# Re-blocking of the attention value product: key tiles split as the first 16 tokens plus two full 128-token tiles, with zero-padded operands for the first 16 keys

A Trainium2 kernel in Tile, reviewed for correctness before it was run.

## The reference

~~~python
import jax, jax.numpy as jnp
from jax import lax
import numpy as np
D_MODEL = 2048
BATCH = 1
SEQ = 256
DEPTH = 1
N_META = 16
EPS = 1e-6
GDN_QK_HEADS = 16
GDN_V_HEADS = 32
GDN_HEAD_DIM = 128
GDN_CONV = 4
GDN_CHUNK = 64
ATT_HEADS = 16
ATT_KV_HEADS = 2
ATT_HEAD_DIM = 128
IDX_HEADS = 16
IDX_HEAD_DIM = 128
TOPK_MAX = 256
Q_BLOCK = 128
NEG = -1e30
ROPE_THETA = 500000.0
ROPE_FRACTION = 4
D_FF = 3 * D_MODEL
FFN_CONV = 3
GDN_QK_W = GDN_QK_HEADS * GDN_HEAD_DIM
GDN_V_W = GDN_V_HEADS * GDN_HEAD_DIM
GDN_CONV_W = 2 * GDN_QK_W + GDN_V_W
ATT_Q_W = ATT_HEADS * ATT_HEAD_DIM
ATT_KV_W = ATT_KV_HEADS * ATT_HEAD_DIM
IDX_Q_W = IDX_HEADS * IDX_HEAD_DIM
IN_SPLITS = (GDN_QK_W, GDN_QK_W, GDN_V_W,
             GDN_V_W, GDN_V_HEADS, GDN_V_HEADS,
             ATT_Q_W, ATT_KV_W, ATT_KV_W,
             IDX_Q_W, IDX_HEAD_DIM, IDX_HEADS,
             D_MODEL, D_MODEL)
D_IN = sum(IN_SPLITS)
kernel_name = 'hybrid_gdn_dsa_gated_block'
def rmsnorm(x, g):
    xf = x.astype(jnp.float32)
    y = xf * lax.rsqrt(jnp.mean(xf * xf, axis=-1, keepdims=True) + EPS)
    return (y * g.astype(jnp.float32)).astype(x.dtype)
def l2norm(x):
    return x * lax.rsqrt(jnp.sum(x * x, axis=-1, keepdims=True) + EPS)
def causal_dwconv(x, w):
    K = w.shape[0]
    L = x.shape[1]
    xp = jnp.pad(x, ((0, 0), (K - 1, 0), (0, 0)))
    y = xp[:, 0:L] * w[0]
    for j in range(1, K):
        y = y + xp[:, j:j + L] * w[j]
    return y
def partial_rope(x, pos):
    r = x.shape[-1] // ROPE_FRACTION
    half = r // 2
    inv = ROPE_THETA ** (-jnp.arange(half, dtype=jnp.float32) / half)
    ang = pos.astype(jnp.float32)[:, None] * inv[None, :]
    cos = jnp.cos(ang)[None, :, None, :]
    sin = jnp.sin(ang)[None, :, None, :]
    xr = x[..., :r].astype(jnp.float32)
    x1, x2 = xr[..., :half], xr[..., half:]
    rot = jnp.concatenate([x1 * cos - x2 * sin, x2 * cos + x1 * sin], axis=-1)
    return jnp.concatenate([rot.astype(x.dtype), x[..., r:]], axis=-1)
def gated_deltanet(q, k, v, z, b, a, conv_w, a_log, dt_bias, norm_g):
    f32 = jnp.float32
    B, L, _ = q.shape
    H, Dh, C = GDN_V_HEADS, GDN_HEAD_DIM, GDN_CHUNK
    qkv = jax.nn.silu(causal_dwconv(jnp.concatenate([q, k, v], axis=-1), conv_w)).astype(f32)
    q, k, v = jnp.split(qkv, [GDN_QK_W, 2 * GDN_QK_W], axis=-1)
    rep = GDN_V_HEADS // GDN_QK_HEADS
    q = jnp.repeat(l2norm(q.reshape(B, L, GDN_QK_HEADS, Dh)), rep, axis=2) * (Dh ** -0.5)
    k = jnp.repeat(l2norm(k.reshape(B, L, GDN_QK_HEADS, Dh)), rep, axis=2)
    v = v.reshape(B, L, H, Dh)
    beta = jax.nn.sigmoid(b.astype(f32))
    g = -jnp.exp(a_log.astype(f32)) * jax.nn.softplus(a.astype(f32) + dt_bias.astype(f32))
    lead = (-N_META) % C
    tail = (-(lead + L)) % C
    n = (lead + L + tail) // C
    def to_chunks(t):
        t = jnp.pad(t, ((0, 0), (lead, tail)) + ((0, 0),) * (t.ndim - 2))
        t = t.reshape((B, n, C) + t.shape[2:])
        return jnp.moveaxis(t, (1, 3), (0, 2))
    incl = jnp.tril(jnp.ones((C, C), dtype=bool))
    strict = jnp.tril(jnp.ones((C, C), dtype=bool), -1)
    eye = jnp.eye(C, dtype=f32)
    def step(S, inp):
        qc, kc, vc, bc, gc = inp
        G = jnp.cumsum(gc, axis=-1)
        diff = G[..., :, None] - G[..., None, :]
        decay = jnp.where(incl, jnp.exp(jnp.where(incl, diff, 0.0)), 0.0)
        kk = jnp.einsum('bhid,bhjd->bhij', kc, kc)
        lower = jnp.where(strict, bc[..., :, None] * kk * decay, 0.0)
        rhs = jnp.concatenate([vc * bc[..., None], kc * (bc * jnp.exp(G))[..., None]], axis=-1)
        sol = lax.linalg.triangular_solve(eye + lower, rhs, left_side=True, lower=True)
        u, w = sol[..., :Dh], sol[..., Dh:]
        v_new = u - jnp.einsum('bhck,bhkv->bhcv', w, S)
        attn = jnp.where(incl, jnp.einsum('bhid,bhjd->bhij', qc, kc) * decay, 0.0)
        o = (jnp.einsum('bhck,bhkv->bhcv', qc * jnp.exp(G)[..., None], S)
             + jnp.einsum('bhij,bhjv->bhiv', attn, v_new))
        G_last = G[..., -1:]
        S = (S * jnp.exp(G_last)[..., None]
             + jnp.einsum('bhck,bhcv->bhkv', kc * jnp.exp(G_last - G)[..., None], v_new))
        return S, o
    S0 = jnp.zeros((B, H, Dh, Dh), f32)
    _, o = lax.scan(step, S0, (to_chunks(q), to_chunks(k), to_chunks(v),
                               to_chunks(beta), to_chunks(g)))
    o = jnp.moveaxis(o, (0, 2), (1, 3)).reshape(B, n * C, H, Dh)[:, lead:lead + L]
    o = rmsnorm(o, norm_g) * jax.nn.silu(z.astype(f32).reshape(B, L, H, Dh))
    return o.reshape(B, L, GDN_V_W).astype(z.dtype)
def dsa_attention(q, k, v, iq, ik, iw, pos):
    f32 = jnp.float32
    B, L, _ = q.shape
    topk = min(TOPK_MAX, L // 4)
    q = partial_rope(q.reshape(B, L, ATT_HEADS, ATT_HEAD_DIM), pos)
    k = partial_rope(k.reshape(B, L, ATT_KV_HEADS, ATT_HEAD_DIM), pos)
    v = v.reshape(B, L, ATT_KV_HEADS, ATT_HEAD_DIM)
    iq = partial_rope(iq.reshape(B, L, IDX_HEADS, IDX_HEAD_DIM), pos)
    ik = partial_rope(ik.reshape(B, L, 1, IDX_HEAD_DIM), pos)[:, :, 0]
    iw = iw.astype(f32) * ((IDX_HEADS ** -0.5) * (IDX_HEAD_DIM ** -0.5))
    nb = -(-L // Q_BLOCK)
    Lp = nb * Q_BLOCK
    group = ATT_HEADS // ATT_KV_HEADS
    key_pos = jnp.arange(L, dtype=jnp.int32)
    def to_blocks(t):
        t = jnp.pad(t, ((0, 0), (0, Lp - L)) + ((0, 0),) * (t.ndim - 2))
        t = t.reshape((B, nb, Q_BLOCK) + t.shape[2:])
        return jnp.moveaxis(t, 1, 0)
    def attend(inp):
        qb, iqb, iwb, start = inp
        t = start + jnp.arange(Q_BLOCK, dtype=jnp.int32)
        visible = key_pos[None, :] <= t[:, None]
        logits = jnp.einsum('bqhd,bsd->bqhs', iqb, ik, preferred_element_type=f32)
        score = jnp.einsum('bqhs,bqh->bqs', jax.nn.relu(logits), iwb)
        score = jnp.where(visible[None], score, NEG)
        _, idx = lax.top_k(score, topk)
        valid = idx <= t[None, :, None]
        ksel = jax.vmap(lambda kk, ii: kk[ii])(k, idx)
        vsel = jax.vmap(lambda vv, ii: vv[ii])(v, idx)
        qg = qb.reshape(B, Q_BLOCK, ATT_KV_HEADS, group, ATT_HEAD_DIM)
        s = jnp.einsum('bqgrd,bqkgd->bqgrk', qg, ksel, preferred_element_type=f32) * (ATT_HEAD_DIM ** -0.5)
        s = jnp.where(valid[:, :, None, None, :], s, NEG)
        p = jax.nn.softmax(s, axis=-1)
        o = jnp.einsum('bqgrk,bqkgd->bqgrd', p.astype(vsel.dtype), vsel)
        return o.reshape(B, Q_BLOCK, ATT_Q_W)
    starts = jnp.arange(nb, dtype=jnp.int32) * Q_BLOCK
    out = lax.map(attend, (to_blocks(q), to_blocks(iq), to_blocks(iw), starts))
    return jnp.moveaxis(out, 0, 1).reshape(B, Lp, ATT_Q_W)[:, :L]
def setup_inputs(seed: int = 0) -> dict:
    key = jax.random.key(seed)
    ks = jax.random.split(key, 18)
    f32 = jnp.float32
    def nrm(k, shape, scale):
        return jax.random.normal(k, shape, f32) * scale
    def gain(k, shape):
        return 1.0 + 0.05 * jax.random.normal(k, shape, f32)
    last_tap = (jnp.arange(FFN_CONV) == FFN_CONV - 1).astype(f32)[:, None]
    return {
        'x': nrm(ks[0], (BATCH, SEQ, D_MODEL), 1.0),
        'meta_tokens': nrm(ks[1], (N_META, D_MODEL), 1.0),
        'mix_pre_g': gain(ks[2], (DEPTH, D_MODEL)),
        'w_in': nrm(ks[3], (DEPTH, D_MODEL, D_IN), D_MODEL ** -0.5),
        'gdn_conv_w': nrm(ks[4], (DEPTH, GDN_CONV, GDN_CONV_W), GDN_CONV ** -0.5),
        'gdn_a_log': jnp.log(jax.random.uniform(ks[5], (DEPTH, GDN_V_HEADS), f32, 1.0, 16.0)),
        'gdn_dt_bias': nrm(ks[6], (DEPTH, GDN_V_HEADS), 0.1),
        'gdn_norm_g': gain(ks[7], (DEPTH, GDN_HEAD_DIM)),
        'w_branch_gdn': nrm(ks[8], (DEPTH, GDN_V_W, D_MODEL), GDN_V_W ** -0.5),
        'w_branch_att': nrm(ks[9], (DEPTH, ATT_Q_W, D_MODEL), ATT_Q_W ** -0.5),
        'w_out': nrm(ks[10], (DEPTH, D_MODEL, D_MODEL), D_MODEL ** -0.5),
        'mix_post_g': gain(ks[11], (DEPTH, D_MODEL)),
        'ffn_pre_g': gain(ks[12], (DEPTH, D_MODEL)),
        'w_up': nrm(ks[13], (DEPTH, D_MODEL, 2 * D_FF), D_MODEL ** -0.5),
        'ffn_conv_w': nrm(ks[14], (DEPTH, FFN_CONV, 2 * D_FF), 0.3) + last_tap,
        'ffn_conv_b': nrm(ks[15], (DEPTH, 2 * D_FF), 0.02),
        'w_down': nrm(ks[16], (DEPTH, D_FF, D_MODEL), D_FF ** -0.5),
        'ffn_post_g': gain(ks[17], (DEPTH, D_MODEL)),
    }
def reference(x, meta_tokens, mix_pre_g, w_in, gdn_conv_w, gdn_a_log, gdn_dt_bias, gdn_norm_g,
              w_branch_gdn, w_branch_att, w_out, mix_post_g, ffn_pre_g, w_up, ffn_conv_w,
              ffn_conv_b, w_down, ffn_post_g):
    B = x.shape[0]
    meta = jnp.broadcast_to(meta_tokens.astype(x.dtype)[None], (B, N_META, D_MODEL))
    h = jnp.concatenate([meta, x], axis=1)
    L = h.shape[1]
    pos = jnp.arange(L, dtype=jnp.int32)
    split_at = np.cumsum(IN_SPLITS)[:-1].tolist()
    for i in range(DEPTH):
        u = rmsnorm(h, mix_pre_g[i])
        (gq, gk, gv, gz, gb, ga, aq, ak, av, iq, ik, iw, gate_gdn, gate_att) = jnp.split(
            u @ w_in[i], split_at, axis=-1)
        y_gdn = gated_deltanet(gq, gk, gv, gz, gb, ga, gdn_conv_w[i], gdn_a_log[i],
                               gdn_dt_bias[i], gdn_norm_g[i]) @ w_branch_gdn[i]
        y_att = dsa_attention(aq, ak, av, iq, ik, iw, pos) @ w_branch_att[i]
        merged = jax.nn.sigmoid(gate_gdn) * y_gdn + jax.nn.sigmoid(gate_att) * y_att
        h = h + rmsnorm(merged @ w_out[i], mix_post_g[i])
        u = rmsnorm(h, ffn_pre_g[i])
        up = causal_dwconv(u @ w_up[i], ffn_conv_w[i]) + ffn_conv_b[i]
        gate, val = jnp.split(up, 2, axis=-1)
        h = h + rmsnorm((jax.nn.silu(gate) * val) @ w_down[i], ffn_post_g[i])
    return h[:, N_META:]
_drawn_inputs = setup_inputs
def setup_inputs(seed=0):
    import zlib
    import numpy as np
    out = dict(_drawn_inputs(seed))
    spreads = {}
    factors = {'gdn_dt_bias': 3.502, 'ffn_conv_b': 3.934}
    for name, (base, spread) in spreads.items():
        noise = np.random.default_rng([zlib.crc32(name.encode()), seed]).standard_normal(out[name].shape)
        drawn = base * np.exp(spread * noise) if base else spread * noise
        out[name] = __import__('jax').numpy.asarray(drawn.astype(out[name].dtype))
    for name, factor in factors.items():
        out[name] = (out[name] * factor).astype(out[name].dtype)
    return out
~~~

## The kernel before

This version passed the check below.

Parts that the change does not touch are left out, as marked.

~~~python
import math
from contextlib import ExitStack
import numpy as np
import concourse.bass as bass
from concourse import mybir
F = mybir.dt.float32
FR = mybir.dt.float32r
AF = mybir.ActivationFunctionType
OP = mybir.AluOpType
AX = mybir.AxisListType
P = 128
L = 272
Q0 = 14
NQ = L - Q0
D = 2048
KT = D // P
DH = 128
NEG = -1e30
TAKEN = -3.0e38
FIRST = 3.0e38
TOPK = min(256, L // 4)
LNEXP = "natural_log_exp_and_others"
_C = dict(gq=0, gk=2048, gv=4096, gz=8192, gb=12288, ga=12320, aq=12352, ak=14400, av=14656,
# ... lines 24 to 31 left out
W_IN = _w_in_units()
# ... lines 33 to 40 left out
UNITS = W_IN + [("batt", c) for c in range(16)] + [("bgdn", (c, h)) for c in range(16) for h in range(2)]
UNITS += [("wout", c) for c in range(16)] + _ffn_units()
GROUPS = {0: 3, UNITS.index(("batt", 0)): 2, UNITS.index(("wout", 0)): 2, UNITS.index(("ug", 0)): 2}
_K, _nk = {}, 0
for _n, _w in (("ident", 128), ("suf", 128), ("bd", 128), ("rc", L), ("rs", L), ("sp", 16), ("lnd", 1)):
    _K[_n] = slice(_nk, _nk + _w)
    _nk += _w
# ... lines 48 to 52 left out
def _constants():
    k = np.zeros((P, _nk), np.float32)
    i = np.arange(P)
    k[:, _K["ident"]] = i[:, None] == i[None, :]
    k[:, _K["suf"]] = i[:, None] > i[None, :]
    k[:, _K["bd"]] = np.repeat(i[:, None] // 32 == np.arange(4)[None, :], 32, axis=1)
# ... lines 59 to 69 left out
class Stream:
    RAW, HI, LO = 3, 5, 4
    def __init__(self, tc, ctx, w):
# ... lines 73 to 79 left out
        self.raw = ctx.enter_context(tc.tile_pool(name="wraw", bufs=self.RAW))
        self.hi_p = ctx.enter_context(tc.tile_pool(name="whi", bufs=self.HI))
        self.lo_p = ctx.enter_context(tc.tile_pool(name="wlo", bufs=self.LO))
        self.t, self.h, self.p = {}, {}, {}
        self.loaded = self.rounded = self.made = 0
    def load(self, upto):
        while self.loaded < min(upto, len(UNITS)):
            u = self.loaded
            self.t[u] = self.raw.tile([P, KT, P], F, name="wraw", tag="wraw")
            self.nc.sync.dma_start(out=self.t[u], in_=self.w[u])
            self.loaded += 1
    def load_rows(self, u, a, b):
        if not a:
            self.t[u] = self.raw.tile([P, KT, P], F, name="wraw", tag="wraw")
            self.loaded += 1
        self.nc.sync.dma_start(out=self.t[u][:, a:b, :], in_=self.w[u, :, a:b, :])
    def split_rows(self, s, a, b):
        if not a:
            self.p[s] = [p.tile([P, 8, P], FR, name=n, tag=n) for p, n in ((self.hi_p, "whi"), (self.lo_p, "wlo"))]
# ... lines 99 to 102 left out
        self.nc.scalar.activation(hi, src, AF.Copy)
        self.nc.vector.tensor_tensor(out=lo, in0=src, in1=hi.bitcast(F), op=OP.subtract)
    def part(self, s):
        u, h = self.order[s]
        return self.t[u][:, 8 * h:8 * h + 8, :]
    def round(self, upto):
        while self.rounded < min(upto, self.n):
            s = self.rounded
            self.h[s] = self.hi_p.tile([P, 8, P], FR, name="whi", tag="whi")
            self.nc.scalar.activation(self.h[s], self.part(s), AF.Copy)
            self.rounded += 1
    def rest(self, upto):
        while self.made < min(upto, self.n):
            s = self.made
            hi = self.h.pop(s)
            lo = self.lo_p.tile([P, 8, P], FR, name="wlo", tag="wlo")
            self.nc.vector.tensor_tensor(out=lo, in0=self.part(s), in1=hi.bitcast(F), op=OP.subtract)
            self.p[s] = (hi, lo)
            u, h = self.order[s]
# ... lines 122 to 128 left out
EV, PE = 0, 1
class Background:
    def __init__(self, most):
        self.q, self.most = [], most
    def add(self, g, phase=EV, post=False):
        self.q.append([g, phase, post])
    def tick(self, phase):
# ... lines 136 to 154 left out
def build(tc, x, w, cst, prm, out):
    nc = tc.nc
    with ExitStack() as ctx:
        ctx.enter_context(tc.manual_schedule())
        pool = lambda c, n, b, **k: c.enter_context(tc.tile_pool(name=n, bufs=b, **k))
# ... lines 160 to 163 left out
        S = Stream(tc, ctx, w)
        rows = pool(ctx, "rows", 60)
        def R(name, dt=F):
            return rows.tile([P, L], dt, name=name, tag="r")
        def BP(name="bp"):
            return psb.tile([P, 512], F, name=name, tag="bp")
        def MM(o, l, r, start=True, stop=True):
            nc.tensor.matmul(o, lhsT=l, rhs=r, start=start, stop=stop)
        def TT(o, a, b, op, eng=None):
            (eng or nc.vector).tensor_tensor(out=o, in0=a, in1=b, op=op)
        def STT(o, a, s, b, op0, op1):
            nc.vector.scalar_tensor_tensor(out=o, in0=a, scalar=s, in1=b, op0=op0, op1=op1)
        def TS(o, a, s1, s2, op0, op1=None, eng=None):
            e = eng or nc.vector
            if op1 is None:
                e.tensor_scalar(out=o, in0=a, scalar1=s1, scalar2=None, op0=op0)
# ... lines 180 to 190 left out
        kc = const.tile([P, _nk], F, name="kc")
        pm = const.tile([P, _nm], F, name="pm")
        K = lambda n: kc[:, _K[n]]
        M = lambda n: pm[:, _M[n]]
        ident = K("ident")
        g0 = const.tile([P, KT], F, name="g0")
        ones = const.tile([P, P], F, name="ones")
        nc.vector.memset(ones, 1.0)
        eps = const.tile([P, 1], F, name="eps")
        nc.vector.memset(eps, 1e-6)
        ones_r = const.tile([P, P], FR, name="oner")
        nc.scalar.preload_act_table_set(LNEXP)
# ... lines 203 to 205 left out
        xa = sp_.tile([P, KT, L], F, name="xa")
# ... lines 207 to 231 left out
        def sums(p, parts):
            for i, a in enumerate(parts):
                MM(p, ones_r, a, start=i == 0, stop=i == 1)
        def rstd(o, parts, n, N):
            p = BP()
            for i, ss in enumerate(parts):
                MM(p[:, :N], ones, ss[:, :N], start=i == 0, stop=i == len(parts) - 1)
            ACT(o, p[:, :N], AF.Ln, scale=1.0 / n, bias=eps)
# ... lines 240 to 252 left out
        for k in range(KT):
# ... lines 254 to 257 left out
            else:
                total(ssb, k, sq, nc.gpsimd)
        del sq
        start.close()
# ... lines 262 to 276 left out
        def gemm(post, hi, lo, t0, n, acc=None, first=True, last=True, m=P, mid=None):
            p = acc if acc is not None else psg.tile([P, 512], F, name="acc", tag="acc")
            for h in range(2):
# ... lines 280 to 283 left out
                for k in range(8):
                    a, b = hi[8 * h + k][:, t0:t0 + n], lo[8 * h + k][:, t0:t0 + n]
                    MM(p[:m, :n], wh[:, k, :m], a, start=first and h + k == 0, stop=False)
                    MM(p[:m, :n], wh[:, k, :m], b, start=False, stop=False)
                    MM(p[:m, :n], wl[:, k, :m], a, start=False, stop=last and h == 1 and k == 7)
                step[0] += 1
                bg.tick(PE)
# ... lines 291 to 296 left out
        def gemms(posts, hi, lo, t0, n, ms=(P, P)):
            ps = [psg.tile([P, 512], F, name="acc", tag="acc") for _ in ms]
            every = range(len(ms))
            for h, turn in [(0, every)] + ([(1, every)] if len(ms) == 2 else [(1, [g]) for g in every]):
                bg.tick(EV)
                S.at(step[0])
                ws = [(*S.p.pop(step[0] + j), ps[g], ms[g]) for j, g in enumerate(turn)]
                for k in range(8):
                    a, b = hi[8 * h + k][:, t0:t0 + n], lo[8 * h + k][:, t0:t0 + n]
                    for wh, wl, p, m in ws:
                        MM(p[:m, :n], wh[:, k, :m], a, start=h + k == 0, stop=False)
                        MM(p[:m, :n], wl[:, k, :m], a, start=False, stop=False)
                    for wh, wl, p, m in ws:
                        MM(p[:m, :n], wh[:, k, :m], b, start=False, stop=h == 1 and k == 7)
                step[0] += len(turn)
                del ws, wh, wl
# ... lines 313 to 317 left out
        spill = dict(
            ao=dram.tile([16, P, NQ], F, name="s_ao"), ga=dram.tile([16, P, NQ], F, name="s_ga"),
            gg=dram.tile([16, P, NQ], F, name="s_gg"), o=dram.tile([32, P, NQ], F, name="s_o"),
        )
        g_dram = dram.tile([32, L], F, name="g_dram")
        b_dram = dram.tile([32, L], F, name="b_dram")
        gp_dram = dram.tile([2, 16, 256], F, name="gp_dram")
        bp_dram = dram.tile([2, 16, 256], F, name="bp_dram")
# ... lines 326 to 328 left out
        att = ExitStack()
        aw = pool(att, "attw", 1)
        mrow = R("mrow")
        grow = R("grow")
        tok = const.tile([P, 2, 32], F, name="btok")
        ntok = const.tile([P, 2, 32], F, name="nbtok")
        b3 = const.tile([16, 32], F, name="b3")
        nb3 = const.tile([16, 32], F, name="nb3")
        ng = const.tile([P, 4, 32], F, name="ng")
        iwt = const.tile([P, 2, 16], F, name="iwt")
        gtok = aw.tile([P, 32], F, name="gtok")
        def post_misc(p):
            s32, s64 = slice(0, 32), slice(32, 64)
            a, e = R("sa"), R("se")
            ea = aw.tile([P, 1], F, name="ea")
            onesr = R("onesr")
            nc.gpsimd.memset(onesr[s64, :144], 1.0)
            t = R("sm")
            TT(t[0:80], p[0:80, :L], r0[0:80], OP.mult)
            p = t
            ACT(mrow[s32], p[s32, :L], AF.Exp, scale=-1.0)
            ACT(a[s64], p[s64, :L], AF.Identity, bias=M("dt")[s64])
            ACT(e[s64], a[s64], AF.Abs)
            ACT(e[s64], e[s64], AF.Exp, scale=-1.0)
            ACT(e[s64], e[s64], AF.Ln, bias=1.0)
            ACT(ea[s64], M("alog")[s64], AF.Exp)
            ACT(mrow[64:80], p[64:80, :L], AF.Copy, scale=(16 ** -0.5) * (128 ** -0.5))
            yield EV
            STT(a[s64], a[s64], 0.0, e[s64], OP.max, OP.add)
            TS(mrow[s64], a[s64], ea[s64], -1.0, OP.mult, OP.mult)
            for a0, a1 in ((0, 128), (128, L)):
                nc.vector.tensor_tensor_scan(out=grow[s64, a0:a1], data0=onesr[s64, :a1 - a0],
                                             data1=mrow[s64, a0:a1], initial=0.0, op0=OP.mult, op1=OP.add)
            nc.sync.dma_start(out=g_dram, in_=grow[s64])
            for d in range(2):
                nc.sync.dma_start(out=gp_dram[d], in_=grow[32 + d:64:2, 0:256])
            TS(mrow[s32], mrow[s32], 1.0, None, OP.add)
            nc.vector.reciprocal(out=mrow[s32], in_=mrow[s32])
            nc.sync.dma_start(out=b_dram, in_=mrow[s32])
            for d in range(2):
                nc.sync.dma_start(out=bp_dram[d], in_=mrow[d:32:2, 0:256])
            bg.add(gen_misc(), PE)
        def gen_misc():
            p = BP()
            parts = ((0, 128), (128, 128), (256, 16))
            for i, (a0, n) in enumerate(parts):
                nc.tensor.transpose(p[:n, 80 * i:80 * i + 80], mrow[0:80, a0:a0 + n], ident[0:80, 0:80])
            q = p[:, 240:]
            for i, a0 in enumerate((16, 144)):
                nc.tensor.transpose(q[:, 80 * i:80 * i + 80], mrow[0:80, a0:a0 + 128], ident[0:80, 0:80])
            for i, (a0, n) in enumerate(parts):
                nc.tensor.transpose(q[:n, 160 + 32 * i:192 + 32 * i], grow[32:64, a0:a0 + n], ident[32:64, 32:64])
            yield EV
            pv = p[:, :160].rearrange("p (t c) -> p t c", t=2)
            ACT(tok, pv[:, :, 0:32])
            ACT(ntok, pv[:, :, 0:32], scale=-1.0)
            ACT(b3, p[:16, 160:192])
            ACT(nb3, p[:16, 160:192], scale=-1.0)
            ACT(gtok, p[:, 32:64])
            ACT(iwt, q[:, :160].rearrange("p (t c) -> p t c", t=2)[:, :, 64:80])
            ACT(ng[:, 0, :], q[:, 160:192], scale=-1.0)
            ACT(ng[:, 2, :], q[:, 192:224], scale=-1.0)
            ACT(ng[:16, 3, :], q[:16, 224:256], scale=-1.0)
            yield PE
            r = BP()
            MM(r[:, :32], K("suf"), gtok)
            yield EV
            ACT(ng[:, 1, :], r[:, :32])
            done.add("misc")
        swap = list(range(16, 32)) + list(range(16))
        def rope(dst, p, t0, n):
            sl = slice(0, 32)
            t1 = aw.tile([32, L], F, name="ro1", tag="ro1", bufs=3)
            t2 = aw.tile([32, L], F, name="ro2", tag="ro2", bufs=3)
            TT(dst[:, :n], p[:, :n], r0[:, t0:t0 + n], OP.mult)
            nc.vector.stream_shuffle(out=t2[:, :n], in_=dst[sl, :n], mask=swap)
            TT(t1[:, :n], dst[sl, :n], K("rc")[sl, t0:t0 + n], OP.mult, nc.gpsimd)
            yield EV
            TT(t2[:, :n], t2[:, :n], K("rs")[sl, t0:t0 + n], OP.mult, nc.gpsimd)
            TT(dst[sl, :n], t1[:, :n], t2[:, :n], OP.add, nc.gpsimd)
        vt = aw.tile([P, 2, 2, P], F, name="vt")
        vt3 = aw.tile([16, 2, P], F, name="vt3")
        qsp = aw.tile([P, 16, 2], F, name="qsp")
        kr, aqr = {}, {}
        score = aw.tile([P, 424], F, name="score")
        SA, SB = slice(0, 144), slice(148, 420)
        nc.vector.memset(score[:, 144:148], FIRST)
        nc.vector.memset(score[:, 420:424], FIRST)
        madd = aw.tile([P, 416], F, name="madd")
        def post_k(name):
            def f(p):
                kr[name] = R("kr" + name)
                yield from rope(kr[name], p, 0, L)
                done.add(name)
            return f
        def post_av(g):
            def f(p):
                r = R("avr")
                TT(r, p[:, :L], r0, OP.mult)
                def gen():
                    t = BP()
                    for i, (a0, n) in enumerate(((0, 128), (128, 128), (256, 16))):
                        nc.tensor.transpose(t[:n, 128 * i:128 * i + 128], r[:, a0:a0 + n], ident)
                    yield EV
                    ACT(vt[:, g], t[:, :256].rearrange("p (t c) -> p t c", t=2))
                    ACT(vt3[:, g], t[:16, 256:384])
                    done.add(("av", g))
                bg.add(gen(), PE)
                return
                yield
            return f
        def post_iq(h):
            def f(p):
                r = R("iqr")
                yield from rope(r, p, 16, 256)
                def gen():
                    yield from until("misc", "ik")
                    yield PE
                    q = BP()
                    MM(q[:, 0:144], r[:, 0:128], kr["ik"][:, 0:144])
                    MM(q[:, 144:416], r[:, 128:256], kr["ik"][:, 0:272])
                    yield EV
                    t = aw.tile([P, 416], F, name="relu", tag="s_a", bufs=3)
                    ACT(t, q[:, :416], AF.Relu)
                    yield EV
                    for i, (sl, a0, a1) in enumerate(((SA, 0, 144), (SB, 144, 416))):
                        c = iwt[:, i, h:h + 1]
                        if h == 0:
                            TS(score[:, sl], t[:, a0:a1], c, None, OP.mult)
                        else:
                            STT(score[:, sl], t[:, a0:a1], c, score[:, sl], OP.mult, OP.add)
                    if h == 15:
                        bg.add(gen_topk())
                bg.add(gen())
            return f
        def gen_topk():
            for sl, n, q0 in ((SA, 144, 16), (SB, 272, 144)):
                nc.gpsimd.affine_select(out=score[:, sl], in_=score[:, sl], pattern=[[-1, n]],
                                        compare_op=OP.is_ge, fill=NEG, base=q0, channel_multiplier=1)
            yield EV
            m8 = aw.tile([P, 2, 8], F, name="m8")
            assert (TOPK + 4) % 8 == 0
            for _ in range((TOPK + 4) // 8):
                for i, sl in enumerate((slice(0, 148), slice(148, 424))):
                    nc.vector.max(out=m8[:, i], in_=score[:, sl])
                    nc.vector.match_replace(out=score[:, sl], in_to_replace=m8[:, i], in_values=score[:, sl],
                                            imm_value=TAKEN)
                yield EV
            for sl, a0, n, q0 in ((SA, 0, 144, 16), (SB, 144, 272, 144)):
                TS(madd[:, a0:a0 + n], score[:, sl], TAKEN, NEG, OP.not_equal, OP.mult)
                nc.gpsimd.affine_select(out=madd[:, a0:a0 + n], in_=madd[:, a0:a0 + n], pattern=[[-1, n]],
                                        compare_op=OP.is_ge, fill=NEG, base=q0, channel_multiplier=1)
            done.add("topk")
        psp = aw.tile([16, 2, 16], F, name="psp")
        ptsp = aw.tile([16, 2, 16], F, name="ptsp")
        def post_aq(h):
            def f(p):
                r = aqr[h] = R("aqr")
                yield from rope(r, p, Q0, NQ)
                nc.gpsimd.tensor_copy(out=qsp[:, h, :], in_=r[:, 0:2])
                if h == 15:
                    bg.add(gen_first())
                    for hh in range(16):
                        bg.add(gen_att(hh))
            return f
        SC = DH ** -0.5
        def gen_first():
            yield PE
            q = BP()
            for g in range(2):
                MM(q[:16, 16 * g:16 * g + 16], qsp[:, 8 * g:8 * g + 8, :], kr[f"ak{g}"][:, 0:16])
            yield EV
            s = aw.tile([16, 2, 16], F, name="s_f")
            m = aw.tile([16, 4], F, name="m_f")
            TT(s, q[:16, :32].rearrange("p (g c) -> p g c", g=2),
               K("sp")[:16, None, :].to_broadcast([16, 2, 16]), OP.add)
            nc.vector.tensor_reduce(out=m[:, 0:2], in_=s, axis=AX.X, op=OP.max, negate=True)
            TS(m[:, 0:2], m[:, 0:2], SC, None, OP.mult)
            yield EV
            for g in range(2):
                ACT(psp[:, g], s[:, g], AF.Exp, scale=SC, bias=m[:, g:g + 1], accum_out=m[:, 2 + g:3 + g])
            yield EV
            nc.vector.reciprocal(out=m[:, 2:4], in_=m[:, 2:4])
            for g in range(2):
                TS(psp[:, g], psp[:, g], m[:, 2 + g:3 + g], None, OP.mult)
            yield PE
            t = BP()
            for g in range(2):
                nc.tensor.transpose(t[:16, 16 * g:16 * g + 16], psp[:, g], ident[:16, :16])
            yield EV
            ACT(ptsp, t[:16, :32].rearrange("p (g c) -> p g c", g=2))
            done.add("first")
        def gen_att(h):
            yield from until("topk", "first", ("av", 0), ("av", 1))
            yield from take(att=3)
            g = h // 8
            kk = kr[f"ak{g}"]
            r = aqr[h]
            yield PE
            q = BP()
            MM(q[:, 0:144], r[:, 2:130], kk[:, 0:144])
            MM(q[:, 144:416], r[:, 130:258], kk)
            yield EV
            s = aw.tile([P, 416], F, name="s_a", tag="s_a", bufs=3)
            mx = aw.tile([P, 4], F, name="mx", tag="mx", bufs=3)
            TT(s, q[:, :416], madd, OP.add)
            for i, sl in enumerate((slice(0, 144), slice(144, 416))):
                nc.vector.tensor_reduce(out=mx[:, i:i + 1], in_=s[:, sl], axis=AX.X, op=OP.max, negate=True)
            TS(mx[:, 0:2], mx[:, 0:2], SC, None, OP.mult)
            yield EV
            for i, sl in enumerate((slice(0, 144), slice(144, 416))):
                ACT(s[:, sl], s[:, sl], AF.Exp, scale=SC, bias=mx[:, i:i + 1], accum_out=mx[:, 2 + i:3 + i])
            yield EV
            nc.vector.reciprocal(out=mx[:, 2:4], in_=mx[:, 2:4])
            for i, sl in enumerate((slice(0, 144), slice(144, 416))):
                TS(s[:, sl], s[:, sl], mx[:, 2 + i:3 + i], None, OP.mult)
            yield PE
            t = BP()
            nc.tensor.transpose(t[:, 0:128], s[:, 0:128], ident)
            nc.tensor.transpose(t[:, 128:256], s[:, 144:272], ident)
            nc.tensor.transpose(t[:, 256:384], s[:, 272:400], ident)
            yield EV
            pt = aw.tile([P, 384], F, name="pt", tag="pt", bufs=3)
            ACT(pt, t[:, :384])
            yield PE
            t3 = BP()
            nc.tensor.transpose(t3[:16, 0:128], s[:, 128:144], ident)
            nc.tensor.transpose(t3[:16, 128:256], s[:, 400:416], ident)
            give("att")
            yield EV
            pt3 = aw.tile([16, 256], F, name="pt3", tag="pt3", bufs=3)
            nc.vector.tensor_copy(out=pt3, in_=t3[:16, :256])
            yield PE
            o = BP()
            MM(o[:, 0:2], vt[0:16, g, 0, :], ptsp[:, g, 2 * (h % 8):2 * (h % 8) + 2])
            MM(o[:, 2:130], vt[:, g, 0, :], pt[:, 0:128], stop=False)
            MM(o[:, 2:130], vt[0:16, g, 1, :], pt3[:, 0:128], start=False)
            MM(o[:, 130:258], vt[:, g, 0, :], pt[:, 128:256], stop=False)
            MM(o[:, 130:258], vt[:, g, 1, :], pt[:, 256:384], start=False, stop=False)
            MM(o[:, 130:258], vt3[:, g, :], pt3[:, 128:256], start=False)
            yield EV
            ro = R("ao")
            ACT(ro[:, :NQ], o[:, :NQ])
            nc.sync.dma_start(out=spill["ao"][h], in_=ro[:, :NQ])
            done.add(("att", h))
        ckk = inv.tile([P, 8, 2, 32], F, name="ckk")
        kq3 = inv.tile([16, 8, 2, 16], F, name="kq3")
        kk_dram = dram.tile([8, 2, 4, 32, 32], F, name="kk_dram")
        k3_dram = dram.tile([8, 16, 16], F, name="k3_dram")
        t_dram = [dram.tile([16, 2, 4, 32, 32], F, name=f"t_dram{b}") for b in range(2)]
        u_dram = [dram.tile([16, 2, 4, 32, 32], F, name=f"u_dram{b}") for b in range(2)]
        u3_dram = [dram.tile([16, 16, 16], F, name=f"u3_dram{b}") for b in range(2)]
        u3 = [None, None]
        n3a = [None, None]
        kq = {}
        raw = {}
        def conv4(dst, p, c, n, off):
            wv = M("gconv")
            t = lambda j: wv[:, 4 * c + j:4 * c + j + 1]
            y, a0 = R("cv"), L - n - off
            TT(y[:, :n + off], p[:, :n + off], r0[:, a0:], OP.mult)
            ACT(dst[:, :n], y[:, off:off + n], scale=t(3))
            yield EV
            for s in range(1, 4):
                a = max(0, s - off)
                STT(dst[:, a:n], y[:, a + off - s:n + off - s], t(3 - s), dst[:, a:n], OP.mult, OP.add)
        def post_gk(h):
            def f(p):
                raw["k", h] = R("kraw")
                yield from conv4(raw["k", h], p, 16 + h, L, 0)
            return f
        def post_gq(h):
            def f(p):
                raw["q", h] = R("qraw")
                yield from conv4(raw["q", h], p, h, NQ, 4)
                if h % 2:
                    yield EV
                    for hh in (h - 1, h):
                        ACT(raw["k", hh], raw["k", hh], AF.Silu)
                        ACT(raw["q", hh][:, :NQ], raw["q", hh][:, :NQ], AF.Silu)
                    nc.scalar.preload_act_table_set(LNEXP)
                    for hh in (h - 1, h):
                        bg.add(gen_kq(hh))
                    if h % 8 == 7:
                        bg.add(gen_inv(h // 8))
            return f
        def gen_kq(h):
            k, q = raw.pop(("k", h)), raw.pop(("q", h))
            both = ((k, L, None, R("kqs")), (q, NQ, K("lnd"), R("kqs")))
            for t, n, _, s in both:
                ACT(s[:, :n], t[:, :n], AF.Square)
            yield EV
            parts = [split(s, n) for t, n, _, s in both]
            for t, n, b, s in both:
                yield PE
                p = BP()
                sums(p[:, :n], parts.pop(0))
                yield EV
                ACT(s[:, :n], p[:, :n], AF.Ln, bias=eps)
                ACT(s[:, :n], s[:, :n], AF.Exp, scale=-0.5, bias=0.0 if b is None else b)
            yield EV
            for t, n, _, s in both:
                TT(t[:, :n], t[:, :n], s[:, :n], OP.mult)
            del both, s, t
            yield EV
            while sum(("head", 2 * j + 1) not in done for j in kq) == 8:
                yield EV
            yield PE
            kq[h] = kqp.tile([P, 2, 416], F, name="kq", tag="kq")
# ... lines 638 to 654 left out
            for j in range(4):
                sl = slice(32 * j, 32 * j + 32)
                for t in range(2):
                    nc.gpsimd.tensor_copy(out=ckk[sl, h % 8, t, :], in_=c[sl, 0, 272 * t + 32 * j:272 * t + 32 * j + 32])
            done.add(("kq", h))
        def gen_inv(b):
            hs = slice(16 * b, 16 * b + 16)
            lm = inv.tile([P, 32, 32], F, name="lm", tag="lm")
            pr = inv.tile([P, 32, 32], F, name="pr", tag="pr")
            tm = inv.tile([P, 32, 32], F, name="tm", tag="tm")
            gb = inv.tile([P, 32], F, name="gb", tag="gb")
            nb = inv.tile([P, 32], F, name="nb", tag="nb")
            l3, p3, t3, e3 = (R(n)[:16, :256].rearrange("p (a b) -> p a b", a=16) for n in ("l3", "p3", "t3", "e3"))
            g3 = inv.tile([16, 2, 16], F, name="g3", tag="g3")
            for d in range(2):
# ... lines 670 to 673 left out
            gsrc = g_dram[hs, 256:272]
            nc.sync.dma_start(out=e3, in_=bass.AP(tensor=gsrc.tensor, offset=gsrc.offset,
                                                  ap=[[0, 16], [L, 16], [1, 16]]))
            yield from until(*[("kq", h) for h in range(8 * b, 8 * b + 8)])
# ... lines 678 to 687 left out
            yield EV
            both = ((32, lm, pr, gb, nb, tm), (16, l3, p3, g3[:, 0, :], g3[:, 1, :], t3))
            TT(e3, e3, ng[:16, 3, hs][:, :, None].to_broadcast([16, 16, 16]), OP.add)
            TS(e3, e3, 0.0, None, OP.min)
            for n, l, kk, g, be, t in both:
# ... lines 693 to 695 left out
                TS(be, be, -1.0, None, OP.mult)
                nc.gpsimd.memset(t, 0.0)
                nc.gpsimd.memset(t.rearrange("p a b -> p (a b)")[:, 0:n * n:n + 1], 1.0)
            yield EV
            ACT(e3, e3, AF.Exp)
# ... lines 701 to 703 left out
            yield EV
            nc.gpsimd.affine_select(out=e3, in_=e3, pattern=[[0, 16], [1, 16]], compare_op=OP.is_ge, fill=0.0,
                                    base=0, channel_multiplier=-1)
            for n, l, kk, g, be, t in both:
# ... lines 708 to 711 left out
            for n, l, kk, g, be, t in both:
                nc.gpsimd.affine_select(out=l, in_=l, pattern=[[1, n], [-1, n]], compare_op=OP.is_gt, fill=0.0,
                                        base=0, channel_multiplier=0)
            a3 = n3a[b] = const.tile([16, 16, 16], F, name=f"a3_{b}")
# ... lines 716 to 718 left out
            for j in range(31):
                for n, l, r, g, be, t in both:
                    eng = nc.vector if n == 32 else nc.gpsimd
                    if j < n - 1:
                        m = P if n == 32 else 16
# ... lines 724 to 729 left out
            yield EV
            nc.gpsimd.tensor_copy(out=pr, in_=tm.rearrange("p a b -> p b a"))
            nc.gpsimd.tensor_copy(out=p3, in_=t3.rearrange("p a b -> p b a"))
            nc.sync.dma_start(out=t_dram[b].rearrange("h t b j i -> (h t b) (j i)"),
                              in_=tm.rearrange("p a b -> p (a b)"))
# ... lines 735 to 739 left out
            u3[b] = const.tile([16, 16, 16], F, name=f"u3_{b}")
# ... lines 741 to 746 left out
        def W(name, shape, bufs):
            return gw[0].tile(shape, F, name=name, tag=name, bufs=bufs)
# ... lines 749 to 766 left out
        def gen_head(h):
# ... lines 768 to 774 left out
            gsrc = g_dram[h:h + 1, :]
            nc.sync.dma_start(out=g, in_=bass.AP(tensor=gsrc.tensor, offset=gsrc.offset, ap=[[0, P], [1, L]]))
            cu = W("cu", [P, 2, 2, 32], 3)
            for i, s in enumerate((u_dram[b], t_dram[b])):
                nc.sync.dma_start(out=cu[:, i], in_=s[td].rearrange("t b j i -> (b j) t i"))
            for _ in range(3 if e < 2 else 1):
                yield EV
            yield from take(late=4)
            dc = W("dc", [P, 416], 2)
            for i, (a0, n, c0) in enumerate(((0, 128, 0), (128, 144, 128), (128, 144, 272))):
                TS(dc[:, c0:c0 + n], g[:, a0:a0 + n], ng[:, i, h:h + 1], 0.0, OP.add, OP.min, nc.gpsimd)
            yield EV
            ACT(dc, dc, AF.Exp)
            u = W("u", [P, 2, P], 4)
            sh = [P, 2, 4, 32]
            TT(u.rearrange("p t (n c) -> p t n c", n=4), cu[:, 0, :, None, :].to_broadcast(sh),
               K("bd").rearrange("p (n c) -> p n c", n=4)[:, None, :, :].to_broadcast(sh), OP.mult, nc.gpsimd)
            yield PE
            t = BP()
            for i, (a0, n) in enumerate(((0, 128), (128, 128), (256, 16))):
                nc.tensor.transpose(t[:n, 128 * i:128 * i + 128], v[:, a0:a0 + n], ident)
            yield EV
            for c0 in (0, 272):
                nc.gpsimd.affine_select(out=dc[:, c0:c0 + 128], in_=dc[:, c0:c0 + 128], pattern=[[1, 128]],
                                        compare_op=OP.is_ge, fill=0.0, base=0, channel_multiplier=-1)
            vb, vb3 = W("vb", [P, 2, P], 4), W("vb3", [16, P], 4)
# ... lines 801 to 806 left out
            TT(nn, c[:, 0, :], dc, OP.mult)
            TT(na, c[:, 1, 14:], dc[:, 14:], OP.mult, nc.gpsimd)
            sec = (nn[:, 0:128], nn[:, 272:400])
            pairs = [(slice(a, a + 32), slice(a + 32, a + 64)) for a in (0, 64)]
# ... lines 811 to 826 left out
            for sa, sb in pairs:
                nc.vector.tensor_copy(out=u[sa, :, sb], in_=p[sa, :64].rearrange("p (t c) -> p t c", t=2))
            del cu
            for i in range(2):
# ... lines 831 to 852 left out
                else:
                    MM(p[:16, :128], nn[:, 256:272], vb[:, 0], stop=False)
                    MM(p[:16, :128], nn[:, 400:416], vb[:, 1], start=False)
                    yield EV
                    STT(vb3, p[:16, :128], nb3[:, h:h + 1], vb3, OP.mult, OP.add)
# ... lines 858 to 863 left out
            p = BP()
            MM(p[:, 0:258], vb[:, 0], na[:, 0:258], stop=False)
            MM(p[:, 114:258], vb[:, 1], na[:, 258:402], start=False, stop=False)
            MM(p[:, 242:258], vb3, n3a[b][:, e, :], start=False)
            give("late")
            yield EV
# ... lines 870 to 896 left out
        def R2(name, dt=F):
            return pools2[0].tile([P, L], dt, name=name, tag="r2")
# ... lines 899 to 907 left out
        for k in range(8):
            total(r0, k, odd[k], nc.vector)
        del odd
        first += [gemm(None, xh, xl, 0, L, acc=BP())]
# ... lines 912 to 1001 left out
        for c in range(16):
            gate_ahead(16 + c)
            p = gemm(None, oh[:16], ol[:16], 0, NQ, last=False)
            gemm(post_bgdn(c), oh[16:], ol[16:], 0, NQ, acc=p, first=False)
        del ah, al, oh, ol
        xr = [R2("xr") for _ in range(16)]
# ... lines 1008 to 1012 left out
        def post_wout(c):
            def f(p):
# ... lines 1015 to 1019 left out
                else:
                    total(ssm[:, :NQ], c, s[:, :NQ], nc.vector if c > 12 else nc.gpsimd)
                mrows.append(m)
                return
# ... lines 1024 to 1035 left out
        def mixed(k):
            m = mrows[k]
            TT(m[:, :NQ], m[:, :NQ], ssm[:, :NQ], OP.mult, nc.gpsimd if k > 2 else nc.vector)
            TT(h2[k][:, :NQ], m[:, :NQ], h2[k][:, :NQ], OP.add)
        mixed(0)
# ... lines 1041 to 1048 left out
        for k in range(16):
            s, e = R("sq2"), k % 3 == 2
            ACT(s[:, :NQ], h2[k][:, :NQ], AF.Square)
            total((ss2p if e else ss2)[:, :NQ], k, s[:, :NQ], nc.gpsimd if e else nc.vector, k in (0, 2))
        first += [gemm(None, uh, ul, 0, NQ), gemm(None, uh, ul, 0, NQ, acc=BP())]
        rstd(ss2[:, :NQ], [ss2, ss2p], D, NQ)
        del mrows
        acth, actl, half = {}, {}, {}
        NS = 256
# ... lines 1058 to 1082 left out
        def post_down(t, c):
            def f(p):
# ... lines 1085 to 1089 left out
                if t == 2:
# ... lines 1091 to 1095 left out
                    else:
                        total(ss3[:, :NS], c, s[:, :NS], nc.vector if c > 12 else nc.gpsimd)
                return
                yield
# ... lines 1100 to 1124 left out
        for i in range(0, 18, 3):
            a, b = [c for c in (i, i + 1) if c < 16], [c for c in (i + 2,) if c < 16]
            for c in a + b:
                scaled(c, nc.gpsimd if c in b else nc.vector)
            for c in a + b:
                added(c, nc.gpsimd if c in b else nc.vector)
_INS = ["x", "w", "cst", "prm"]
def _pack(i):
# ... lines 1133 to 1139 left out
    def put(u, m):
        w[u, :, :, :m.shape[1]] = m.reshape(KT, P, m.shape[1]).transpose(1, 0, 2)
    for u, (n, c) in enumerate(UNITS):
        if n == "misc":
            put(u, np.concatenate([w_in[:, _C["gb"]:_C["gb"] + 64], w_in[:, _C["iw"]:_C["iw"] + 16]], axis=1))
# ... lines 1145 to 1166 left out
def kernel(**inputs):
# ... lines 1168 to 1170 left out
    arrays = _pack(inputs)
    nc = _bacc.Bacc("TRN2", target_bir_lowering=False, num_devices=1)
    args = [nc.dram_tensor(f"in_{n}_dram", arrays[n].shape, F, kind="ExternalInput").ap() for n in _INS]
    out = nc.dram_tensor("out_0_dram", (KT, P, 256), F, kind="ExternalOutput").ap()
# ... lines 1175 to 1180 left out
~~~

## The change

The probability-times-value step of the sparse attention is regrouped so that each head needs three full-height matmuls instead of six, some of which contracted over only 16 keys. The 272 keys are cut into tokens 0–15, 16–143 and 144–271. The two query blocks then share one matmul for keys 16–143, and the first 16 keys serve all 258 query columns at once. The 16-key part is held in `vm` and `ptsp`, which are zeroed over all 128 partitions so that the contraction runs at full height.

~~~diff
--- before.py
+++ after.py
@@ -406,9 +406,10 @@
             yield EV
             TT(t2[:, :n], t2[:, :n], K("rs")[sl, t0:t0 + n], OP.mult, nc.gpsimd)
             TT(dst[sl, :n], t1[:, :n], t2[:, :n], OP.add, nc.gpsimd)
         vt = aw.tile([P, 2, 2, P], F, name="vt")
-        vt3 = aw.tile([16, 2, P], F, name="vt3")
+        vm = aw.tile([P, 2, P], F, name="vm")
+        nc.gpsimd.memset(vm, 0.0)
         qsp = aw.tile([P, 16, 2], F, name="qsp")
         kr, aqr = {}, {}
         score = aw.tile([P, 424], F, name="score")
         SA, SB = slice(0, 144), slice(148, 420)
@@ -426,13 +427,13 @@
                 r = R("avr")
                 TT(r, p[:, :L], r0, OP.mult)
                 def gen():
                     t = BP()
-                    for i, (a0, n) in enumerate(((0, 128), (128, 128), (256, 16))):
-                        nc.tensor.transpose(t[:n, 128 * i:128 * i + 128], r[:, a0:a0 + n], ident)
+                    for i, a0 in enumerate((16, 144, 0)):
+                        nc.tensor.transpose(t[:, 128 * i:128 * i + 128], r[:, a0:a0 + 128], ident)
                     yield EV
                     ACT(vt[:, g], t[:, :256].rearrange("p (t c) -> p t c", t=2))
-                    ACT(vt3[:, g], t[:16, 256:384])
+                    ACT(vm[:16, g], t[:16, 256:384])
                     done.add(("av", g))
                 bg.add(gen(), PE)
                 return
                 yield
@@ -479,9 +480,10 @@
                 nc.gpsimd.affine_select(out=madd[:, a0:a0 + n], in_=madd[:, a0:a0 + n], pattern=[[-1, n]],
                                         compare_op=OP.is_ge, fill=NEG, base=q0, channel_multiplier=1)
             done.add("topk")
         psp = aw.tile([16, 2, 16], F, name="psp")
-        ptsp = aw.tile([16, 2, 16], F, name="ptsp")
+        ptsp = aw.tile([P, 2, 16], F, name="ptsp")
+        nc.gpsimd.memset(ptsp, 0.0)
         def post_aq(h):
             def f(p):
                 r = aqr[h] = R("aqr")
                 yield from rope(r, p, Q0, NQ)
@@ -515,9 +517,9 @@
             t = BP()
             for g in range(2):
                 nc.tensor.transpose(t[:16, 16 * g:16 * g + 16], psp[:, g], ident[:16, :16])
             yield EV
-            ACT(ptsp, t[:16, :32].rearrange("p (g c) -> p g c", g=2))
+            ACT(ptsp[:16], t[:16, :32].rearrange("p (g c) -> p g c", g=2))
             done.add("first")
         def gen_att(h):
             yield from until("topk", "first", ("av", 0), ("av", 1))
             yield from take(att=3)
@@ -543,30 +545,28 @@
             for i, sl in enumerate((slice(0, 144), slice(144, 416))):
                 TS(s[:, sl], s[:, sl], mx[:, 2 + i:3 + i], None, OP.mult)
             yield PE
             t = BP()
-            nc.tensor.transpose(t[:, 0:128], s[:, 0:128], ident)
-            nc.tensor.transpose(t[:, 128:256], s[:, 144:272], ident)
-            nc.tensor.transpose(t[:, 256:384], s[:, 272:400], ident)
+            nc.tensor.transpose(t[:, 0:128], s[:, 16:144], ident)
+            nc.tensor.transpose(t[:, 128:256], s[:, 160:288], ident)
+            nc.tensor.transpose(t[:, 256:384], s[:, 288:416], ident)
             yield EV
             pt = aw.tile([P, 384], F, name="pt", tag="pt", bufs=3)
             ACT(pt, t[:, :384])
             yield PE
             t3 = BP()
-            nc.tensor.transpose(t3[:16, 0:128], s[:, 128:144], ident)
-            nc.tensor.transpose(t3[:16, 128:256], s[:, 400:416], ident)
+            nc.tensor.transpose(t3[:, 0:128], s[:, 0:128], ident)
+            nc.tensor.transpose(t3[:, 128:256], s[:, 144:272], ident)
             give("att")
             yield EV
-            pt3 = aw.tile([16, 256], F, name="pt3", tag="pt3", bufs=3)
-            nc.vector.tensor_copy(out=pt3, in_=t3[:16, :256])
+            pt3 = aw.tile([P, NQ], F, name="pt3", tag="pt3", bufs=3)
+            nc.gpsimd.tensor_copy(out=pt3[:, 0:2], in_=ptsp[:, g, 2 * (h % 8):2 * (h % 8) + 2])
+            nc.vector.tensor_copy(out=pt3[:, 2:], in_=t3[:, :256])
             yield PE
             o = BP()
-            MM(o[:, 0:2], vt[0:16, g, 0, :], ptsp[:, g, 2 * (h % 8):2 * (h % 8) + 2])
-            MM(o[:, 2:130], vt[:, g, 0, :], pt[:, 0:128], stop=False)
-            MM(o[:, 2:130], vt[0:16, g, 1, :], pt3[:, 0:128], start=False)
-            MM(o[:, 130:258], vt[:, g, 0, :], pt[:, 128:256], stop=False)
-            MM(o[:, 130:258], vt[:, g, 1, :], pt[:, 256:384], start=False, stop=False)
-            MM(o[:, 130:258], vt3[:, g, :], pt3[:, 128:256], start=False)
+            MM(o[:, :NQ], vm[:, g], pt3, stop=False)
+            MM(o[:, 2:NQ], vt[:, g, 0, :], pt[:, 0:256], start=False, stop=False)
+            MM(o[:, 130:NQ], vt[:, g, 1, :], pt[:, 256:384], start=False)
             yield EV
             ro = R("ao")
             ACT(ro[:, :NQ], o[:, :NQ])
             nc.sync.dma_start(out=spill["ao"][h], in_=ro[:, :NQ])
~~~

## The check

The check is the build for the chip, then a run in the instruction-level simulator with its race detector on. The run must end, and the outputs must be finite and agree with the reference within bounds. The ways it can end:

A. it passes
B. a data race: two accesses to the same memory (SBUF, PSUM or DRAM) that nothing orders, a PSUM bank conflict among them
C. a semaphore race: a wait that different increments can meet, or an increment or clear that is not ordered with a wait and can change what the wait sees
D. deadlock or hang: instructions wait on each other for ever, whether the build finds the cycle, the simulator stops, or the run times out
E. NaN or inf turns up in an output or on the way
F. wrong values: finite, but they differ from the reference by more than the check allows
G. a read of memory that was never written or still holds another tile's data, or an access out of bounds
H. the build refuses the kernel: no space, an operand or instruction that the hardware rules do not allow, or a check of the builder such as low-precision accumulation
I. the chip stops the program with an error

## The review, before the run

**Key and query indices.** `s[:, 0:144]` holds queries 16–143 against keys 0–143. `s[:, 144:416]` holds queries 144–271 against keys 0–271.
- The new transposes into `t` take `s[:, 16:144]` (keys 16–143, first block), `s[:, 160:288]` (160 = 144 + 16, so keys 16–143, second block) and `s[:, 288:416]` (keys 144–271).
- `vt` comes from `r[:, 16:144]` and `r[:, 144:272]`, and 144 + 128 = 272 = L, so it stays in bounds and matches.
- `vm[:16, g]` takes rows 0–15 of the transpose of `r[:, 0:128]`, which are tokens 0–15.
- `t3` takes `s[:, 0:128]` and `s[:, 144:272]`. Its rows 0–15 are keys 0–15 of each block.

Every (query, key) pair is counted once. Rows 16–127 of `t3` repeat keys 16–127, but they meet zero rows of `vm`.

**Zero padding.** `nc.gpsimd.memset(vm, 0.0)` and `nc.gpsimd.memset(ptsp, 0.0)` cover all 128 partitions and are issued at set-up. The later `ACT(vm[:16, g], ...)` and `ACT(ptsp[:16], ...)` overwrite only partitions 0–15. The overlap makes Tile order each after its memset. The rows of `t3` that meet zeros are softmax probabilities and therefore finite, so no 0 × NaN arises. No byte of `pt3` is unwritten: columns 0:2 come from `ptsp` and columns 2:258 from `t3[:, :256]`.

**PSUM accumulation in `o`.** The first matmul writes `o[:, :NQ]` with start set, 258 columns inside one 512-column bank. The second adds into 2:258 with `pt[:, 0:256]`, 256 columns on both sides. The third adds into 130:258 with `pt[:, 256:384]`, 128 columns on both sides.

One start now clears and sets the written-bits for every column before anything accumulates. This agrees with the rule for accumulation groups in the Trainium skill's "PSUM — Partial Sum Buffer". Stop is set only on the last, narrower matmul. `gen_head` already does the same with `MM(p[:, 0:258], ... stop=False)` followed by 114:258 and 242:258, and that code passed.

**`pt3` with two writers.** GpSimd writes columns 0:2 and VectorE writes columns 2:258. The ranges are disjoint, and both must land before the PE read, which Tile's tracking covers.

The slot reuse deserves a closer look, because the tag has `bufs=3` and the first writer is now GpSimd. Head h+3 passes `take(att=3)` only after an earlier head has run `give("att")`. It then has several phases to go before its own `t3` transposes. By then head h has issued its `o` matmuls.

VectorE's copy waits on those later transposes, and matmuls complete in program order. So even without its own slot wait, the VectorE write follows the old read. The GpSimd write, as the first write, carries the slot's wait.

**Engine rules.** `nc.gpsimd.tensor_copy` reads `ptsp` in SBUF and writes SBUF. The PSUM read of `t3` stays on VectorE, so the ban on GpSimd touching PSUM holds. All operands are fp32 and start at partition 0.

**Deadlock.** The number of `BP()` tiles per head, their order, the `take`/`give` counts and the `done` keys are unchanged. `until("topk", "first", ("av", 0), ("av", 1))` still places the writes of `ptsp`, `vt` and `vm` earlier in program order. The new waits all point backwards.

**Two early query columns.** The old code multiplied `vt[0:16, g, 0, :]` by `ptsp`. The new code multiplies `vm[:, g]` by `pt3[:, 0:2]`. These are the same 16 keys and the same slice `2 * (h % 8)`.

**Space, the least trusted place.** `vm` replaces `vt3` at the same 1 KiB per partition. `ptsp` stays at 128 bytes per partition, since a 16-partition tile already reserved all partitions. `pt3` grows from 1024 to 1032 bytes, which is 24 bytes over three buffers, or 96 if each is padded to 32 bytes. SBUF is heavily used here: weight streaming takes 60 KiB and `rows` 60 × 1088 bytes. Some pool sizes are not shown, so the slack cannot be computed. An overflow would need a margin below about 100 bytes.

**Numerics.** The sums are the same terms in fp32, added in another order, plus exact zeros.

Chances: A 0.91, B 0.015, C 0.005, D 0.01, E 0.005, F 0.015, G 0.01, H 0.025, I 0.005.
Forecast: A

## The result

The version passed the check. It also gave the right result on a Trainium2 chip.

## Which parts matter

Each of these was run through the same check:

- the change without its part at lines 483 to 483 (from `ptsp = aw.tile([16, 2, 16], F, name="ptsp")`) of the kernel before: was refused by the build ("AssertionError: tensor_copy partition size mismatch: AP[0] has 128 partitions, AP[1] has 16 partitions /   line 924, in build: gemm(posts[name](c), xh, xl, t0, n) /   line 281, in gemm: bg.tick(EV)")

## Why

The change holds because the key ranges, the padding and the accumulation flags all moved together.

**Key ranges.** The old cut was 0–127, 128–255 and 256–271. The new cut is 0–15, 16–143 and 144–271, and both operands follow it.
- `vt` comes from `r[:, a0:a0 + 128]` at 16 and 144.
- The probabilities come from `s[:, 16:144]`, `s[:, 160:288]` and `s[:, 288:416]`. The second block of `s` starts at column 144, so 160 is key 16 and 288 is key 144.

Had the first transpose stayed at `s[:, 0:128]`, probabilities for keys 0–127 would have met values for keys 16–143. The result would have been finite and wrong (not run).

**Padding.** `MM(o[:, :NQ], vm[:, g], pt3, stop=False)` contracts over 128 partitions, but only 16 carry the wanted keys.
- In columns 2:258 of `pt3`, rows 16–127 are real probabilities of keys 16–127. Those keys are also counted through `vt`. The zero rows from `nc.gpsimd.memset(vm, 0.0)` cancel the repeat.
- In columns 0:2 the zeros of `ptsp` keep rows 16–127 finite, since zero times NaN is NaN.
- `ACT(vm[:16, g], t[:16, 256:384])` leaves the zero rows alone. Writing all 128 rows there would have counted keys 16–127 twice (not run).

**The height of `ptsp`.** One run decides part of this. With `ptsp` left at 16 partitions and without its memset, which belongs to the same part of the change, the build refused the kernel with "tensor_copy partition size mismatch: AP[0] has 128 partitions, AP[1] has 16 partitions". That fits the copy into `pt3[:, 0:2]`, which has 128 partitions. The full-height tile is therefore needed for that copy, as written, to build. That run does not test the zeros, because it stopped before any values existed.

**Accumulation.** The three matmuls into `o` share one bank. Only the first has the default start, and it covers every column of `o[:, :NQ]`. The next two carry `start=False` on 2:258 and 130:258, so they add. If the second had kept the default start, on the chip it would have overwritten 2:258 and lost the term for keys 0–15 (not run). The old code ran separate groups for 0:2, 2:130 and 130:258 one after another, and each was finished before the next start cleared the bank's bits.

**Two writers of `pt3`.** GpSimd writes 0:2 and VectorE writes 2:258. The ranges are disjoint, and both copies precede the matmul in code order, so Tile makes the matmul wait for both. The count of three buffers and the order of `take` and `give` are unchanged. GpSimd now makes the first write to the slot, and what it waits for lies in an earlier head's matmuls.

**PSUM access.** GpSimd reads `ptsp`, which is in SBUF. VectorE still reads `t3`. Had GpSimd been given the `t3` copy, it would have broken the rule that it cannot touch PSUM (not run).

**What stays open.** The one run that dropped a memset, that of `ptsp`, also dropped the tile's height and stopped in the build. No run drops the memset of `vm`, moves a transpose or changes a start flag. The effect of each of those on the values is argued from the code. The pass shows that the tiles fit, but not by how much. No timing is shown, so whether three matmuls beat six here is not settled.

## On a chip

The result states that this version also gave the right result on a Trainium2 chip, so the values are confirmed there for the run that was made. By the Trainium skill's "PSUM — Partial Sum Buffer" the chip's accumulation bits persist between kernels and a mistake raises no error. The start on the code's first matmul into `o` clears them for the whole bank, which removes that dependence here. Nothing shown says how often the chip run was repeated.

## The review in hindsight

The forecast of A was right. Two steps decided it. One was working out the column offsets, such as 160 = 144 + 16, to show that each query and key pair is counted once. The other was the note that rows 16–127 of `t3` "meet zero rows of `vm`", joined to the check that the one start covers all 258 columns.

There are two small gaps. For the new copy the review checked where the operands live ("reads `ptsp` in SBUF and writes SBUF") but never compared their partition counts. The run with `ptsp` left at 16 partitions shows that this is a condition of the build. It holds here because `ptsp` became `[P, 2, 16]`, which the review had noted for the zeros and for space.

The sentence "By then head h has issued its `o` matmuls" rests on the background scheduler, whose body is left out, so it could not be closed from code. The argument against a race did not need it, since the slot's reuse is ordered by Tile. That no deadlock over the slot arises still rests on that order, and the place of the `pt3` writes in it did not change.

Naming SBUF space as the least trusted place was reasonable, because some pool sizes were not visible. The build then showed that the tiles fit.

## What to carry to other kernels

When a short contraction is padded to full height, check both operands on the padded rows: one side must be exactly zero and the other finite. Check too that every copy between the tiles has equal partition counts, since the build refuses a copy from 16 partitions to 128. When several accumulation groups in one PSUM bank are merged, let the one matmul with start come first and cover all the columns, and give every later one `start=False`. When tiles of an index range are cut anew, recompute each offset on both operands.
